# A change to a kernel

A Trainium2 kernel in Tile. Each change is traced through the code before it is run; then its result is given, and at the end why.

## The inputs

From the reference program:

~~~python
D_MODEL = 1024
BATCH = 1
SEQ = 512
DEPTH = 2
N_EVEN = (DEPTH + 1) // 2
N_ODD = DEPTH // 2
RMS_EPS = 1e-6
A_HEADS = 8
A_KV_HEADS = 2
A_HEAD_DIM = 64
A_WINDOW = 128
B_HEADS = 4
B_KEY_DIM = 64
B_VAL_DIM = 128
B_GATE_RANK = 16
B_GATE_TAU = 16.0
B_CHUNK = 64
C_HEADS = 8
C_HEAD_DIM = 128
C_BLOCK = 256
C_TOPK = 3
C_ROW_BLOCK = 128
REL_BUCKETS = 32
REL_MAX_DIST = 128
REL_HEADS = 8
MOE_GROUPS = 4
MOE_EXPERTS_PER_GROUP = 8
MOE_EXPERTS = MOE_GROUPS * MOE_EXPERTS_PER_GROUP
MOE_TOPK = 2
MOE_HIDDEN = 512
MOE_ROW_BLOCK = 128
EVEN_SPLITS = (A_HEADS * A_HEAD_DIM, A_KV_HEADS * A_HEAD_DIM, A_KV_HEADS * A_HEAD_DIM,
               B_HEADS * B_KEY_DIM, B_HEADS * B_KEY_DIM, B_HEADS * B_VAL_DIM,
               B_HEADS * B_VAL_DIM, B_GATE_RANK)
EVEN_IN = sum(EVEN_SPLITS)
EVEN_MIX = A_HEADS * A_HEAD_DIM + B_HEADS * B_VAL_DIM
ODD_MIX = C_HEADS * C_HEAD_DIM
kernel_name = 'hybrid_swa_gla_moba_hmoe_block'
_drawn_inputs = setup_inputs
def setup_inputs(seed: int = 0) -> dict:
    key = jax.random.key(seed)
    ks = iter(jax.random.split(key, 32))
    D = D_MODEL
    def nrm(shape, s):
        return jax.random.normal(next(ks), shape, jnp.float32) * s
    return {
        'x': nrm((BATCH, SEQ, D), 1.0),
        'c': nrm((BATCH, D), 1.0),
        'rel_bias': nrm((REL_BUCKETS, REL_HEADS), 0.5),
        'ada_w': nrm((DEPTH, D, 6 * D), 0.5 * D ** -0.5),
        'ada_b': nrm((DEPTH, 6 * D), 0.02),
        'norm1_w': 1.0 + nrm((DEPTH, D), 0.05),
        'norm2_w': 1.0 + nrm((DEPTH, D), 0.05),
        'even_w_in': nrm((N_EVEN, D, EVEN_IN), D ** -0.5),
        'even_w_out': nrm((N_EVEN, EVEN_MIX, D), EVEN_MIX ** -0.5),
        'a_q_norm': 1.0 + nrm((N_EVEN, A_HEAD_DIM), 0.05),
        'a_k_norm': 1.0 + nrm((N_EVEN, A_HEAD_DIM), 0.05),
        'a_sinks': nrm((N_EVEN, A_HEADS), 0.5),
        'b_gate_up': nrm((N_EVEN, B_GATE_RANK, B_HEADS * B_KEY_DIM), B_GATE_RANK ** -0.5),
        'b_gate_bias': nrm((N_EVEN, B_HEADS * B_KEY_DIM), 0.1),
        'b_out_norm': 1.0 + nrm((N_EVEN, B_VAL_DIM), 0.05),
        'odd_w_in': nrm((N_ODD, D, 3 * ODD_MIX), D ** -0.5),
        'odd_w_out': nrm((N_ODD, ODD_MIX, D), ODD_MIX ** -0.5),
        'c_q_norm': 1.0 + nrm((N_ODD, C_HEAD_DIM), 0.05),
        'c_k_norm': 1.0 + nrm((N_ODD, C_HEAD_DIM), 0.05),
        'moe_w_group': nrm((DEPTH, D, MOE_GROUPS), D ** -0.5),
        'moe_b_group': nrm((DEPTH, MOE_GROUPS), 0.01),
        'moe_w_expert': nrm((DEPTH, D, MOE_EXPERTS), D ** -0.5),
        'moe_b_expert': nrm((DEPTH, MOE_EXPERTS), 0.01),
        'moe_w1': nrm((DEPTH, MOE_EXPERTS, D, MOE_HIDDEN), D ** -0.5),
        'moe_w3': nrm((DEPTH, MOE_EXPERTS, D, MOE_HIDDEN), D ** -0.5),
        'moe_w2': nrm((DEPTH, MOE_EXPERTS, MOE_HIDDEN, D), MOE_HIDDEN ** -0.5),
    }
def setup_inputs(seed=0):
    import zlib
    import numpy as np
    out = dict(_drawn_inputs(seed))
    spreads = {}
    factors = {'a_q_norm': 8.0,
     'a_k_norm': 7.074,
     'a_sinks': 46.208,
     'b_gate_bias': 4.244,
     'b_out_norm': 4.119,
     'c_q_norm': 8.0,
     'c_k_norm': 8.0,
     'moe_b_group': 8.0,
     'moe_b_expert': 7.882}
    for name, (base, spread) in spreads.items():
        noise = np.random.default_rng([zlib.crc32(name.encode()), seed]).standard_normal(out[name].shape)
        drawn = base * np.exp(spread * noise) if base else spread * noise
        out[name] = jnp.asarray(drawn.astype(out[name].dtype))
    for name, factor in factors.items():
        out[name] = (out[name] * factor).astype(out[name].dtype)
    return out
~~~

## The kernel

This version passes the check below. Parts that the changes do not touch are left out, as marked.

~~~python
from contextlib import ExitStack
from collections import deque
import concourse.bass as bass
import concourse.tile as tile
from concourse import mybir
from concourse._compat import with_exitstack
F32 = mybir.dt.float32
F32R = mybir.dt.float32r
BF16 = mybir.dt.bfloat16
I32 = mybir.dt.int32
AF = mybir.ActivationFunctionType
OP = mybir.AluOpType
AX = mybir.AxisListType
DRAM = bass.MemoryType.DRAM
PSUM = bass.MemoryType.PSUM
P = 128
D = 1024
T = 512
KT = D // P
NT = T // P
E = 32
WIN = 64
HID = 512
NEG = -1.0e30
BIG = 4096.0
GSPLIT = 2
COMB = ((), (), (), (0,), (1,), (2,), (3,), (4,))
class Ring:
    def __init__(self, nc):
        self.nc = nc
        self.free = deque()
        self.pending = deque()
        self.loaded = {}
        self.where = {}
    def add(self, tiles, kind):
        for t in tiles:
            self.free.append((t, kind))
        self.pump()
    def drop(self, kind):
        self.free = deque(f for f in self.free if f[1] != kind)
        assert all(v[1] != kind for v in self.loaded.values())
    def push(self, key, fill, kinds="AB"):
        self.pending.append((key, fill, kinds))
    def pump(self):
        while self.pending:
            key, fill, kinds = self.pending[0]
            slot = next((f for f in self.free if f[1] in kinds), None)
            if slot is None:
                return
            self.free.remove(slot)
            self.pending.popleft()
            fill(slot[0])
            self.loaded[key] = slot
    def get(self, key):
        self.pump()
        return self.loaded[key][0]
    def done(self, key):
        self.free.append(self.loaded.pop(key))
        self.pump()
@with_exitstack
def tile_hybrid_block(ctx, tc, a, out, stop=None, dbg=None):
    nc = tc.nc
    V, S, G, PE, SP = nc.vector, nc.scalar, nc.gpsimd, nc.tensor, nc.sync
    def pool(stack, name, bufs=1, side="left", space=None):
        kw = dict(name=name, bufs=bufs)
        if space is not None:
            kw["space"] = space
        else:
            kw["side"] = side
            kw["reuse_waits"] = "tile"
        return stack.enter_context(tc.tile_pool(**kw))
# ... lines 72 to 75 left out
    cf = cst.tile([P, 544], F32, name="cf")
    ident, umat, slotrow, down32, jmat = cf[:, 0:128], cf[:, 128:256], cf[:, 256:384], cf[:, 384:416], cf[:, 416:544]
    x_t = cst.tile([P, NT, D], F32, name="x")
    ones = cst.tile([P, P], F32, name="ones")
    V.memset(ones, 1.0)
    onesb = cst.tile([P, P], BF16, name="onesb")
    V.memset(onesb, 1.0)
    trib = cst.tile([P, P], BF16, name="trib")
    sinkb = cst.tile([P, 8], F32, name="sinkb")
    farb = cst.tile([P, 8], F32, name="farb")
    wr = cst.tile([P, KT, 36], F32, name="wr")
    br = cst.tile([P, 36], F32, name="br")
    def load_small():
        G.dma_start(sinkb, a["a_sinks"][0:1, :].broadcast_to([P, 8]))
        G.dma_start(farb, a["rel_bias"][31:32, :].broadcast_to([P, 8]))
    def load_router(l):
        S.dma_start(wr[:, :, 0:4], a["moe_w_group"][l].rearrange("(k p) g -> p k g", p=P))
        S.dma_start(wr[:, :, 4:36], a["moe_w_expert"][l].rearrange("(k p) g -> p k g", p=P))
        S.dma_start(br[:, 0:4], a["moe_b_group"][l:l + 1, :].broadcast_to([P, 4]))
        S.dma_start(br[:, 4:36], a["moe_b_expert"][l:l + 1, :].broadcast_to([P, 32]))
    cols = cst.tile([P, 45], F32, name="cols")
    adabc = cst.tile([P, 96], F32, name="adabc")
    cond = cst.tile([P, KT], F32, name="cond")
    qk_e = cst.tile([P, 1], F32, name="qk_e")
    qk_o = cst.tile([P, 1], F32, name="qk_o")
    base = cst.tile([P, 1], F32, name="base")
    mcol = [[cst.tile([P, KT], F32, name=f"mc{l}_{j}") for j in range(4)] for l in range(2)]
    g2r = cst.tile([P, 512], F32, name="g2r")
    r2 = cst.tile([P, NT], F32, name="r2")
    lgt = cst.tile([P, NT, 36], F32, name="lgt")
    vbias = dram.tile([8, 768], F32, name="vbias")
    ring, aring = Ring(nc), Ring(nc)
    NA, NC, NB = 3, 2, 9
    slots_c = []
    def q_ada_cols(j, c):
        def fill(t):
            SP.dma_start(
                t.rearrange("p (k c) -> p k c", k=8),
                a["ada_w"][0, :, 1024 * j + 256 * c:1024 * j + 256 * c + 256].rearrange("(k p) c -> p k c", p=P))
        ring.push(("adac", j, c), fill, "CTA")
    ada = deque()
    def q_ada(l, j):
        for k in range(KT):
            def fill(t, k=k):
                SP.dma_start(t, a["ada_w"][l, 128 * k:128 * k + 128, 1024 * j:1024 * j + 1024])
            aring.push((l, j, k), fill, "C")
            ada.append((l, j, k))
    def q_cols(key, w, c0, n):
        kk = 2048 // n
        for i in range(KT // kk):
            def fill(t, i=i):
                SP.dma_start(
                    t.rearrange("p (k c) -> p k c", k=kk),
                    w[128 * kk * i:128 * kk * (i + 1), c0:c0 + n].rearrange("(k p) c -> p k c", p=P))
            yield (key, i), fill
    def q_wout(l):
        for i in range(4):
            def fill(t, i=i):
                tv = t.rearrange("p (k c) -> p k c", k=2)
                if l == 0 and i < 2:
                    w = a["even_w_out"][0]
                    for kv in range(2):
                        r = kv * 256 + 128 * i
                        SP.dma_start(tv[kv * 64:kv * 64 + 64, :, :],
                                     w[r:r + 128, :].rearrange("(k p) c -> p k c", p=64))
                else:
                    w = a["even_w_out"][0] if l == 0 else a["odd_w_out"][0]
                    SP.dma_start(tv, w[256 * i:256 * i + 256, :].rearrange("(k p) c -> p k c", p=P))
# ... lines 144 to 146 left out
            def fill(t, i=i):
                tv = t.rearrange("p (k m c) -> p k m c", k=2, m=2)
                for m, w in enumerate((a["moe_w1"], a["moe_w3"])):
                    SP.dma_start(tv[:, :, m, :],
                                 w[l, e, 256 * i:256 * i + 256, :].rearrange("(k p) c -> p k c", p=P))
            ring.push(("w13", l, e, i), fill, "ABC")
        for i in range(2):
            def fill(t, i=i):
                SP.dma_start(t.rearrange("p (k c) -> p k c", k=2),
                             a["moe_w2"][l, e, 256 * i:256 * i + 256, :].rearrange("(k p) c -> p k c", p=P))
            ring.push(("w2", l, e, i), fill, "ABC")
    def q_list(items):
        for it in items:
            ring.push(it[0], it[1], "A")
# ... lines 161 to 180 left out
    def rsqrt(sm, ss, n, inv, tag, out=None):
        v = sm.tile([P, n], F32, name=f"rv_{tag}")
        y = sm.tile([P, n], F32, name=f"ry_{tag}")
        t = sm.tile([P, n], F32, name=f"rt_{tag}")
        V.tensor_scalar(v, ss, inv, 1e-6, op0=OP.mult, op1=OP.add)
        S.activation(t, v, AF.Ln)
        S.activation(y, t, AF.Exp, scale=-0.5)
        V.scalar_tensor_tensor(t, y, -0.5, y, op0=OP.mult, op1=OP.mult)
        V.tensor_tensor(t, t, v, OP.mult)
        r = y if out is None else out
        V.scalar_tensor_tensor(r, t, 1.5, y, op0=OP.add, op1=OP.mult)
        return r
    acc_of, g1_of = {}, []
    def scale_col(l, j, m, k0, n):
        n0 = 8 + (0 if j == 1 else 16) + 8 * l + k0
        V.scalar_tensor_tensor(m, m, 1.0, cols[:, n0:n0 + n], op0=OP.add, op1=OP.mult)
    def ada_cols(tmp, ps, condb, quart, j, c):
        key = ("adac", j, c)
        w = ring.get(key).rearrange("p (k c) -> p k c", k=8)
        acc = tmp.tile([P, 256], F32, name="adac", bufs=2)
        if j == 1:
            p = ps.tile([P, 512], F32, name="pa")
# ... lines 203 to 212 left out
        p = ps.tile([P, 512], F32, name="pa")
# ... lines 214 to 219 left out
    def ada_step(tmp, ps, n=1):
        for _ in range(n):
# ... lines 222 to 226 left out
            if k == 0:
                rows = [tmp.tile([1, 512], F32, name="adarow", bufs=2) for _ in range(2 * (j in (2, 5)))]
                for h, row in enumerate(rows):
                    S.dma_start(row, a["ada_b"][lm:lm + 1, 1024 * j + 512 * h:1024 * j + 512 * h + 512])
                acc_of[lm, j] = tmp.tile([P, D], F32, name="adaacc"), rows
# ... lines 232 to 239 left out
            if j in (2, 5):
                p = None
                for h in range(2):
                    hs = slice(512 * h, 512 * h + 512)
                    if j == 2 or h == 0:
                        p = ps.tile([P, 512], F32, name="pa")
# ... lines 246 to 252 left out
            else:
                p = ps.tile([P, 512], F32, name="pa")
# ... lines 255 to 261 left out
    def transpose_to(ps, blocks, name="pa"):
        t = ps.tile([P, 512], F32, name=name)
        for i, b in enumerate(blocks):
            PE.transpose(t[:, 128 * i:128 * i + 128], b, ident)
        return t
    for l in range(2):
        s1, s2 = "left", "right"
        with ExitStack() as att:
            hp = pool(att, f"hT{l}", side=s2)
            hTh = hp.tile([P, KT, T], F32R, name=f"hTh{l}")
            hTl = hp.tile([P, KT, T], F32R, name=f"hTl{l}")
# ... lines 273 to 276 left out
            g1_of.append(com.tile([P, D], F32, name="g1"))
            def split_w(src, flat=True):
                hi = com.tile([P, 512], F32R, name="whi", bufs=2)
                lo = com.tile([P, 512], F32R, name="wlo", bufs=2)
                S.copy(hi, src)
                G.tensor_tensor(lo, src, hi.bitcast(F32), OP.subtract)
                return hi, lo
            def proj_tok(key, n_ada):
                banks = [ppP.tile([P, 512], F32, name="pp") for _ in range(NT)]
# ... lines 286 to 296 left out
            def proj_T(get, m, n_ada):
                bank = ppP.tile([P, 512], F32, name="pp")
                for q in range(2):
                    hi = com.tile([P, 4, 128], F32R, name="whi", bufs=2)
                    lo = com.tile([P, 4, 128], F32R, name="wlo", bufs=2)
# ... lines 302 to 311 left out
            def head_norm(src, nh, hd, dst):
                sq = com.tile([P, 512], F32, name="sq", bufs=2)
                S.activation(sq[:, 0:nh * hd], src, AF.Square)
                st = sm.tile([P, nh], F32, name=f"st{nh}")
                V.tensor_reduce(st, sq[:, 0:nh * hd].rearrange("p (h d) -> p h d", h=nh), axis=AX.X, op=OP.add)
                r = rsqrt(sm, st, nh, 1.0 / hd, f"h{nh}")
                V.tensor_tensor(dst, src.rearrange("p (h d) -> p h d", h=nh),
                                r.unsqueeze(2).broadcast_to([P, nh, hd]), OP.mult)
            def fetch_raw(bank):
                raw = com.tile([P, 512], F32, name="raw", bufs=2)
                S.copy(raw, bank)
                return raw
            if l == 0:
                per = pool(att, "per0", side=s1)
                oAh = per.tile([P, 4, T], F32R, name="oAh")
                oAl = per.tile([P, 4, T], F32R, name="oAl")
                vb = per.tile([P, NT, 512], F32, name="vb")
                kbT = per.tile([P, 2, T], F32, name="kbT")
                qbT = per.tile([P, 2, T], F32, name="qbT")
                kd = per.tile([P, NT, 256], F32, name="kd")
                dec = per.tile([P, 2, 8], F32, name="dec")
                wab = per.tile([P, KT, 16], F32, name="wab")
            else:
                qkp = pool(att, "qk1", side=s2)
                per = pool(att, "per1", side=s1)
                qg1 = qkp.tile([P, 4, T], F32, name="qg1")
                kg1 = qkp.tile([P, 4, T], F32, name="kg1")
                oA = [per.tile([P, 4, T], F32R, name=f"o{n}") for n in ("Ah", "Al")]
                strip1 = per.tile([P, 4, 256], F32, name="strip1")
            with ExitStack() as ln:
                tmp = pool(ln, f"lnt{l}", side=s1)
                if l == 0:
                    rowsb = tmp.tile([45, P], F32, name="rowsb")
                    SP.dma_start(rowsb, a["ROWS"])
                    SP.dma_start(cf, a["CF"][:, 0:544])
                    condb = tmp.tile([P, KT, 32], F32, name="condb")
                    quart = tmp.tile([P, 1], F32, name="quart")
                    S.dma_start(quart, a["CF"][:, 672:673])
                    adabr = tmp.tile([96, P], F32, name="adabr")
# ... lines 351 to 353 left out
                    slots_c += [wA.tile([P, 2048], F32, name=f"wC{i}") for i in range(NC)]
                    slots_a = [wA.tile([P, 2048], F32, name=f"wA{i}") for i in range(NA)]
                    ring.add(slots_c, "C")
                    ring.add([tmp.tile([P, 2048], F32, name=f"wT{i}") for i in range(2)], "T")
                    ring.add(slots_a, "A")
                    cf2 = tmp.tile([P, 128], F32, name="cf2")
                    G.dma_start(cf2, a["CF"][:, 544:672])
                    relb = tmp.tile([33, 8], F32, name="relb")
# ... lines 362 to 365 left out
                    p = ppA.tile([P, 512], F32, name="pa")
                    PE.transpose(p[:, 0:45], rowsb, ident[0:45, 0:45])
                    V.tensor_copy(cols, p[:, 0:45])
                    e8 = sm.tile([P, KT], F32, name="e8")
# ... lines 370 to 374 left out
                    p = ppA.tile([P, 512], F32, name="pa")
# ... lines 376 to 379 left out
                ss = sm.tile([P, NT], F32, name="ss")
                xn = tmp.tile([P, NT, D], F32, name="xn")
# ... lines 382 to 393 left out
                for k in range(KT):
# ... lines 395 to 398 left out
                    t = tmp.tile([P, T], F32, name="ht", bufs=2)
# ... lines 400 to 405 left out
                if l == 0:
                    for h in range(2):
                        hs = slice(384 * h, 384 * h + 384)
                        cb = com.tile([33, 512], F32, name="raw", bufs=2)
                        G.dma_start(cb[:, 0:384], a["CB"][:, hs])
                        p = ppA.tile([P, 512], F32, name="pa")
                        PE.matmul(p[0:8, 0:384], relb, cb[:, 0:384], start=True, stop=True)
                        vrow = com.tile([8, 512], F32, name="sq", bufs=2)
# ... lines 414 to 428 left out
            def add_out(banks, i, c2, eng):
                cs = slice(512 * c2, 512 * c2 + 512)
                yt = com.tile([P, 512], F32, name="sq", bufs=2)
                V.tensor_tensor(yt, banks, g1_of[l][:, cs], OP.mult)
                eng.tensor_tensor(x_t[:, i, cs], x_t[:, i, cs], yt, OP.add)
            def out_a(c2, oh, ol):
                banks = [ppP.tile([P, 512], F32, name="pp") for _ in range(NT)]
# ... lines 436 to 448 left out
            def split_wout():
                for k in range(4):
                    w = ring.get(("wo", l, 2 + k // 2)).rearrange("p (k c) -> p k c", k=2)[:, k % 2, :]
                    hi, lo = whf[:, 1024 * k:1024 * k + 1024], wlf[:, 1024 * k:1024 * k + 1024]
                    S.copy(hi, w)
                    G.tensor_tensor(lo, w, hi.bitcast(F32), OP.subtract)
                    if k % 2 == 1:
                        ring.done(("wo", l, 2 + k // 2))
            def out_b(i, oh, ol):
                ts = slice(128 * i, 128 * i + 128)
                banks = [ppP.tile([P, 512], F32, name="pp") for _ in range(2)]
                for c2 in range(2):
                    for k in range(4):
                        cs = slice(1024 * k + 512 * c2, 1024 * k + 512 * c2 + 512)
                        for o_, wf, st_, sp_ in ((oh, whf, k == 0, False), (oh, wlf, False, False),
                                                 (ol, whf, False, k == 3)):
                            PE.matmul(banks[c2], o_[:, k, ts], wf[:, cs], start=st_, stop=sp_)
                    add_out(banks[c2], i, c2, V)
            sc2, sh2 = mcol[l][2], mcol[l][3]
            def fold_router():
                t = com.tile([P, KT, 36], F32, name="sq", bufs=2)
                V.tensor_tensor(t, wr, sh2.unsqueeze(2).broadcast_to([P, KT, 36]), OP.mult)
                p = ppA.tile([P, 512], F32, name="pa")
                for k in range(KT):
                    PE.matmul(p[:, 0:36], ones, t[:, k, :], start=(k == 0), stop=(k == KT - 1))
                V.tensor_tensor(br, p[:, 0:36], br, OP.add)
                V.tensor_tensor(wr, wr, sc2.unsqueeze(2).broadcast_to([P, KT, 36]), OP.mult)
            def norm2(tmp, i):
                junk = tmp.tile([P, D], F32, name="xn2")
                ss = sm.tile([P, 1], F32, name="ss2")
# ... lines 479 to 481 left out
                for q in range(2):
                    t = com.tile([P, 4, 128], F32, name=("raw", ("stg", "pt")[l])[q], bufs=2 + l * q)
# ... lines 484 to 486 left out
                p = ppA.tile([P, 512], F32, name="pa")
# ... lines 488 to 490 left out
            def flip_strip(dst, kind, h0, hk):
                vba = vbias[:]
                S.dma_start(hk, bass.AP(tensor=vba.tensor, offset=vba.offset + 384 * kind + 768 * h0,
                                        ap=[[1, 128], [768, 2], [1, 256]]))
                p = ppA.tile([P, 512], F32, name="pa")
                PE.matmul(p, jmat, hk, start=True, stop=True)
                S.copy(dst, p.rearrange("p (h c) -> p h c", h=2))
            if l == 0:
                sq_ = ExitStack()
                per2 = pool(sq_, "swq", side=s1)
                qT = per2.tile([P, 4, T], F32, name="qT")
                kT = per2.tile([P, T], F32, name="kT")
                va = per2.tile([P, NT, 128], F32, name="va")
# ... lines 504 to 517 left out
                with ExitStack() as g1s:
                    gp = pool(g1s, "gla", side=s1)
                    guprow = gp.tile([17, 256], F32, name="guprow")
                    S.dma_start(guprow[0:16, :], a["b_gate_up"][0])
                    S.dma_start(guprow[16:17, :], a["b_gate_bias"][0:1, :])
                    abT = gp.tile([17, T], F32, name="abT")
                    V.memset(abT, 1.0)
                    la = gp.tile([P, NT, 256], F32, name="la")
                    eb = [gp.tile([P, T], F32, name=f"eb{q}") for q in range(2)]
                    kdT = gp.tile([P, 8, 64], F32, name="kdT")
                    b = proj_T(lambda q: wab[:, 4 * q:4 * q + 4, :], 16, 1)
                    V.tensor_copy(abT[0:16, :], b[0:16, :])
                    for i in range(NT):
                        p = ppA.tile([P, 512], F32, name="pa")
                        PE.matmul(p[:, 0:256], abT[:, 128 * i:128 * i + 128], guprow, start=True, stop=True)
                        az = com.tile([P, 512], F32, name="sq", bufs=2)[:, 0:256]
# ... lines 534 to 537 left out
                    for pr in range(2):
                        p = ppA.tile([P, 512], F32, name="pa")
# ... lines 540 to 552 left out
                for i in range(NT):
                    raw = fetch_raw(banks[i])
                    stg = com.tile([P, 4, 2, 64], F32, name="stg", bufs=2)
# ... lines 556 to 559 left out
                with ExitStack() as sw:
                    swp = pool(sw, "swa", side=s1)
                    strip = swp.tile([P, 8, 256], F32, name="strip")
                    for h0 in range(0, 8, 2):
                        hk = swp.tile([P, 2, 2, 256], F32, name="lg", bufs=3)
                        flip_strip(strip[:, h0:h0 + 2, :], 0, h0, hk[:, 0])
                    sink2 = sinkb.rearrange("p (v a b) -> p a v b", v=2, a=2)
                    def swa_a(g2, n):
                        k0 = 0 if n == 0 else 128
                        nk = 128 + k0
                        pk = [ppA.tile([P, 512], F32, name="pa") for _ in range(2)]
                        lg = swp.tile([P, 2, 2, 256], F32, name="lg", bufs=3)
                        m4 = sm.tile([P, 4], F32, name="m4")
                        den = sm.tile([P, 4], F32, name="den")
                        es = sm.tile([P, 4], F32, name="es")
# ... lines 575 to 603 left out
                    def swa_b(g2, n, lg):
                        nb = 1 if n == 0 else 2
                        pt = swp.tile([P, 2, 2, 256], F32, name="pt", bufs=2)
# ... lines 607 to 611 left out
                        po = ppA.tile([P, 512], F32, name="pa")
# ... lines 613 to 634 left out
                srb = gp.tile([P, 4, T], F32, name="srb")
                st = gp.tile([P, 8, 2, 128], F32, name="state")
# ... lines 637 to 640 left out
                for c in range(7):
                    i, r0 = c // 2, 64 * (c % 2)
                    p = ppA.tile([P, 512], F32, name="pa")
# ... lines 644 to 652 left out
                for hh in range(4):
                    def get(q, hh=hh):
                        return ring.get(("rb", q)).rearrange("p (k c) -> p k c", k=4)[:, :, 128 * hh:128 * hh + 128]
                    b = proj_T(get, 128, 1)
                    s1t = com.tile([P, 512], F32, name="sq", bufs=2)
# ... lines 658 to 664 left out
                oBh = op_.tile([P, 4, T], F32R, name="oBh")
                oBl = op_.tile([P, 4, T], F32R, name="oBl")
                at_of, stg_of = {}, {}
                def gla_a(i):
                    ts = slice(128 * i, 128 * i + 128)
                    at = at_of[i] = gp.tile([P, 4, 128], F32, name="at", bufs=2)
                    pa2 = [ppA.tile([P, 512], F32, name="pa") for _ in range(2)]
                    for hh in range(4):
                        pr, od = hh // 2, hh % 2
                        PE.matmul(pa2[od][:, 128 * pr:128 * pr + 128], kbT[64 * od:64 * od + 64, pr, ts],
                                  qbT[64 * od:64 * od + 64, pr, ts], start=True, stop=True)
                    for od in range(2):
                        V.tensor_tensor(at[:, od::2, :], pa2[od][:, 0:256].rearrange("p (h q) -> p h q", h=2),
                                        umat.unsqueeze(1).broadcast_to([P, 2, 128]), OP.mult)
                def gla_b(i):
                    at = at_of.pop(i)
                    stg = stg_of[i] = com.tile([P, 4, 128], F32, name="stg", bufs=2)
                    for od in range(2):
                        po = ppA.tile([P, 512], F32, name="pa")
# ... lines 684 to 696 left out
                def gla_c(i):
                    ts = slice(128 * i, 128 * i + 128)
                    stg = stg_of.pop(i)
                    p = transpose_to(ppA, [stg[:, hh] for hh in range(4)])
                    ob = com.tile([P, 4, 128], F32, name="sq", bufs=2)
                    V.tensor_tensor(ob, p.rearrange("p (h t) -> p h t", h=4), srb[:, :, ts], OP.mult)
                    S.copy(oBh[:, :, ts], ob)
                    V.tensor_tensor(oBl[:, :, ts], ob, oBh[:, :, ts].bitcast(F32), OP.subtract)
# ... lines 705 to 735 left out
            else:
                g0 = ExitStack()
                g0p = pool(g0, "g0", side=s1)
                vts = [g0p.tile([P, NT, 512], F32, name="vt0")]
                qg = [g0p.tile([P, 4, T], F32, name="qg0"), qg1]
                kg = [g0p.tile([P, 4, T], F32, name="kg0"), kg1]
                strips = [g0p.tile([P, 4, 256], F32, name="strip0"), strip1]
                oT = [oA]
                def prep_strip(g):
                    for h0 in range(0, 4, 2):
                        hk = com.tile([P, 512], F32, name="lg", bufs=3)
                        flip_strip(strips[g][:, h0:h0 + 2, :], 1, 4 * g + h0,
                                   hk.rearrange("p (h c) -> p h c", h=2))
                def qk_proj(j, g):
                    banks = proj_tok(("o", j, g), 0 if j == g == 0 else 1)
                    for i in range(NT):
                        raw = fetch_raw(banks[i])
                        rv = raw.rearrange("p (h d) -> p h d", h=4)
                        head_norm(raw, 4, 128, rv)
                        p = transpose_to(ppA, [rv[:, hh] for hh in range(4)]).rearrange("p (h t) -> p h t", h=4)
                        ts = slice(128 * i, 128 * i + 128)
                        if j == 0:
                            V.tensor_scalar(qg[g][:, :, ts], p, qk_o, None, op0=OP.mult)
                        else:
                            S.copy(kg[g][:, :, ts], p)
                def v_proj(g):
                    banks = proj_tok(("o", 2, g), 1)
                    for i in range(NT):
                        S.copy(vts[g][:, i, :], banks[i])
                def unit_a(g, i, hh):
                    nk = 128 * (i + 1)
                    p = ppA.tile([P, 512], F32, name="pa")
                    PE.matmul(p[:, 0:nk], qg[g][:, hh, 128 * i:128 * i + 128], kg[g][:, hh, 0:nk], start=True, stop=True)
                    lg = com.tile([P, 512], F32, name="lg", bufs=3)
                    m1 = sm.tile([P, 1], F32, name="m1")
                    nf, h = max(nk - 256, 0), 4 * g + hh
                    if nf:
                        m0 = sm.tile([P, 1], F32, name="m0")
# ... lines 774 to 778 left out
                    dn = sm.tile([P, 1], F32, name="dn")
# ... lines 780 to 783 left out
                def unit_b(g, i, hh, lg):
                    nk = 128 * (i + 1)
                    pt = com.tile([P, 512], F32, name="pt", bufs=3)
                    p = transpose_to(ppA, [lg[:, 128 * j:128 * j + 128] for j in range(i + 1)])
                    S.copy(pt[:, 0:nk], p[:, 0:nk])
                    po = ppA.tile([P, 512], F32, name="pa")
# ... lines 790 to 796 left out
                def units(g, i):
                    last = None
                    for hh in range(4):
                        lg = unit_a(g, i, hh)
                        if last is not None:
                            unit_b(*last)
                        last = (g, i, hh, lg)
                    unit_b(*last)
# ... lines 805 to 819 left out
                vts.append(g1p.tile([P, NT, 512], F32, name="vt1"))
                oB = [g1p.tile([P, 4, T], F32R, name=f"o{n}") for n in ("Bh", "Bl")]
# ... lines 822 to 846 left out
        h2h = h2p.tile([P, NT, D], F32R, name=f"h2h{l}")
        h2l = h2p.tile([P, NT, D], F32R, name=f"h2l{l}")
        wB = pool(moe, f"wB{l}", side=s1)
        ring.add([wB.tile([P, 2048], F32, name=f"wB{l}_{i}") for i in range(NB)], "B")
        tiles = ((0, 1, 2, 3), (3, 2, 1, 0))[l]
        mk_ = pool(moe, f"mk{l}", side=s1)
        rd = mk_.tile([P, NT, E], F32, name="rd")
        gd = mk_.tile([P, NT, E], F32, name="gd")
        cnt = mk_.tile([1, E], I32, name="cnt")
        with ExitStack() as rt:
            rp = pool(rt, f"rt{l}", side=s1)
            ps = pool(rt, f"rtp{l}", bufs=2, space=PSUM)
            def rtile(shape, name, dt=F32):
                return rp.tile([P] + shape, dt, name=name)
            def bc(ap, n):
                return ap.unsqueeze(2).broadcast_to([P, NT, n])
            for i in tiles:
                S.activation(h2h[:, i, :], x_t[:, i, :], AF.Identity, scale=r2[:, i:i + 1])
                if i != tiles[3]:
                    t = rp.tile([P, D], F32, name="hx", bufs=2)
                    S.activation(t, x_t[:, i, :], AF.Identity, scale=r2[:, i:i + 1])
                    G.tensor_tensor(h2l[:, i, :], t, h2h[:, i, :].bitcast(F32), OP.subtract)
            def first_max(src, n, tag):
                m = rtile([NT], f"m_{tag}")
                V.tensor_reduce(m, src, axis=AX.X, op=OP.max)
                w = rtile([NT, n], f"w_{tag}")
                V.tensor_tensor(w, src, bc(m, n), OP.is_equal)
                V.tensor_tensor(w, w, down32[:, 0:n].unsqueeze(1).broadcast_to([P, NT, n]), OP.mult)
                f = rtile([NT], f"f_{tag}")
                V.tensor_reduce(f, w, axis=AX.X, op=OP.max)
                V.tensor_tensor(w, w, bc(f, n), OP.is_equal)
                return m, w
            gl_ = lgt[:, :, 0:4]
            gm, goh = first_max(gl_, 4, "g")
            V.tensor_scalar(goh, goh, -NEG, NEG, op0=OP.mult, op1=OP.add)
            ml = rtile([NT, E], "ml")
            V.tensor_tensor(ml.rearrange("p t (g e) -> p t g e", g=4),
                            lgt[:, :, 4:36].rearrange("p t (g e) -> p t g e", g=4),
                            goh.unsqueeze(3).broadcast_to([P, NT, 4, 8]), OP.add)
            v1, mk1 = first_max(ml, E, "1")
            V.scalar_tensor_tensor(ml, mk1, 2 * NEG, ml, op0=OP.mult, op1=OP.add)
# ... lines 888 to 890 left out
            pr_ = ps.tile([P, NT, E], F32, name="prk")
            for i in range(NT):
                for i2_ in range(i + 1):
                    PE.matmul(pr_[:, i, :], trib if i2_ == i else onesb, mkb[:, i2_, :], start=(i2_ == 0), stop=(i2_ == i))
            pc = ps.tile([P, E], F32, name="pcn")
            for i in range(NT):
                PE.matmul(pc, onesb, mkb[:, i, :], start=(i == 0), stop=(i == NT - 1))
            md = rtile([NT, E], "md")
            V.tensor_scalar(md, mkb, BIG, -BIG, op0=OP.mult, op1=OP.add)
            V.tensor_tensor(rd, pr_, md, OP.add)
            V.tensor_copy(cnt, pc[0:1, :])
            ge = rtile([NT, 4], "ge")
            tc.keep_in_program_order(V.tensor_tensor(ge, gl_, bc(gm, 4), OP.subtract))
            S.activation(ge, ge, AF.Exp)
            pg = rtile([NT], "pg")
            V.tensor_reduce(pg, ge, axis=AX.X, op=OP.add)
            V.reciprocal(pg, pg)
            ex = rtile([NT], "ex")
            tc.keep_in_program_order(V.tensor_tensor(ex, v2, v1, OP.subtract))
            S.activation(ex, ex, AF.Exp)
            g_1 = rtile([NT], "g_1")
# ... lines 912 to 919 left out
        if stop == f"route_{l}":
            dbg(rd.rearrange("p i e -> p (i e)"), 0, 128)
            dbg(gd.rearrange("p i e -> p (i e)"), 1, 128)
            return
        ps = pool(moe, f"mps{l}", bufs=1, space=PSUM)
        mt = pool(moe, f"mt{l}", side=s2)
        mu = pool(moe, f"mu{l}", side=s2)
        def select(rdx, m, tag):
            sel = (mu if tag else mt).tile([P, NT, m], F32R, name=f"sel{tag}")
            ne = m // WIN
            V.tensor_tensor(sel.rearrange("p i (e s) -> p i e s", e=ne),
                            slotrow[:, 0:m].rearrange("p (e s) -> p e s", e=ne).unsqueeze(1).broadcast_to([P, NT, ne, WIN]),
                            rdx.unsqueeze(3).broadcast_to([P, NT, ne, WIN]), OP.is_equal)
            return sel
        def gather(sel, m, h, psn):
            cs = slice(512 * h, 512 * h + 512)
            p = ps.tile([P, 512], F32, name=psn, bufs=1)
            for i in range(NT):
                PE.matmul(p[0:m], sel[:, i, :], h2h[:, i, cs], start=(i == 0), stop=False)
                PE.matmul(p[0:m], sel[:, i, :], h2l[:, i, cs], start=False, stop=(i == NT - 1))
                yield p
        def modulate(dst, src, kk, eng):
            if eng is S:
                S.activation(dst, src, AF.Identity, scale=sc2[:, kk:kk + 1], bias=sh2[:, kk:kk + 1])
            else:
                V.tensor_scalar(dst, src, sc2[:, kk:kk + 1], sh2[:, kk:kk + 1], op0=OP.mult, op1=OP.add)
        def flip_rows(xg, xT, q):
            p = ps.tile([P, 512], F32, name="tr", bufs=2)
            for k in range(4):
                PE.transpose(p[:, 128 * k:128 * k + 128], xg[:, 512 * q + 128 * k:512 * q + 128 * k + 128], ident)
            for k in range(4):
                modulate(xT[:, 4 * q + k, :], p[:, 128 * k:128 * k + 128], 4 * q + k, (V, S)[k % 2])
        def flip_sel(sel, m, psn, nb, tag):
            p = ps.tile([P, 512], F32, name=psn, bufs=nb)
            for i in range(NT):
                PE.transpose(p[0:m, 128 * i:128 * i + 128], sel[:, i, :].bitcast(F32), ident)
            s2s = []
            for ee in range(m // WIN):
                t = (mu if tag else mt).tile([P, T], F32R, name=f"s2{tag}", bufs=1 if tag else 4)
                S.copy(t[0:64], p[64 * ee:64 * ee + 64])
                V.tensor_copy(t[64:128], p[64 * ee:64 * ee + 64])
                s2s.append(t)
            return s2s
        def stage1_k(e, p, xT, off, k):
            w = ring.get(("w13", l, e, k // 2)).rearrange("p (k m c) -> p k m c", k=2, m=2)
            for h in range(2):
                PE.matmul(p[64 * h:64 * h + 64, :], xT[:, k, off:off + 64], w[:, k % 2, :, 256 * h:256 * h + 256],
                          start=(k == 0), stop=(k == KT - 1), skip_group_check=True)
        def act(p, tag):
            gt = mu.tile([P, 256], F32, name=tag)
            S.activation(gt, p[:, 0:256], AF.Silu)
            V.tensor_tensor(gt, gt, p[:, 256:512], OP.mult)
            return gt
        def flip_hidden(gt, psn, nb):
            p = ps.tile([P, 512], F32, name=psn, bufs=nb)
            for c2 in range(2):
                PE.transpose(p[:, 128 * c2:128 * c2 + 128], gt[:, 128 * c2:128 * c2 + 128], ident)
            gT = mu.tile([P, 2, 128], F32, name="gT")
            S.copy(gT, p[:, 0:256].rearrange("p (c s) -> p c s", c=2))
            return gT
        def stage2(e, gT, psn, between={}, low=(G, V)):
            py = ps.tile([P, 512], F32, name=psn, bufs=1)
            for kt in range(4):
                for do in between.get(kt, ()):
                    do()
                w = ring.get(("w2", l, e, kt // 2)).rearrange("p (k c) -> p k c", k=2)
                for h in range(2):
                    PE.matmul(py[64 * h:64 * h + 64, :], gT[:, kt % 2, 64 * (kt // 2):64 * (kt // 2) + 64],
                              w[:, kt % 2, 512 * h:512 * h + 512], start=(kt == 0), stop=(kt == 3),
                              skip_group_check=True)
            yt = mu.tile([P, 512], F32, name="ytm")
            V.tensor_tensor(yt, py, g2r, OP.mult)
            y2 = mu.tile([P, 2, 512], F32R, name="y2", bufs=2)
            for h in range(2):
                hs, ls = slice(64 * h, 64 * h + 64), slice(64 - 64 * h, 128 - 64 * h)
                S.copy(y2[hs, h, :], yt[hs])
                low[h].tensor_tensor(y2[ls, h, :], yt[hs], y2[hs, h, :].bitcast(F32), OP.subtract)
            return y2
        def combine(e, s2, y2, j, psn, nb, tmp=None):
            i, h = j // 2, j % 2
            p = ps.tile([P, 512], F32, name=psn, bufs=nb)
            PE.matmul(p, s2[:, 128 * i:128 * i + 128], y2[:, h, :], start=True, stop=True)
            xs = x_t[:, i, 512 * h:512 * h + 512]
            if tmp is None:
                V.scalar_tensor_tensor(xs, p, gd[:, i, e:e + 1], xs, op0=OP.mult, op1=OP.add)
            else:
                t = mu.tile([P, 512], F32, name=tmp)
                S.activation(t, p, AF.Identity, scale=gd[:, i, e:e + 1])
                G.tensor_tensor(xs, xs, t, OP.add)
        ready, part = {}, {}
        def prep_a(pr):
            sel = select(rd[:, :, 2 * pr:2 * pr + 2], 128, "")
            xg = mt.tile([P, D], F32, name="xg")
            part[pr] = (sel, xg)
        def prep_x(pr):
            ready[pr] = [mt.tile([P, KT, 128], F32, name="xT"), None]
        def prep_s(pr):
            ready[pr][1] = flip_sel(part[pr][0], 128, "tr", 2, "")
        def overflow(e, cv):
            V.memset(base, float(WIN))
            with tc.For_i(1, (cv + (WIN - 1)) // WIN):
                rdw = mu.tile([P, NT], F32, name="rdw")
                V.tensor_scalar(rdw, rd[:, :, e], base, None, op0=OP.subtract)
                sel = select(rdw.unsqueeze(2), WIN, "o")
                xgo = mu.tile([P, 512], F32, name="ytm")
                for h, (psn, eng) in enumerate((("ov", V.tensor_copy), ("py", S.copy))):
                    for p in gather(sel, WIN, h, psn):
                        pass
                    eng(xgo[64 * h:64 * h + 64], p[0:64])
                xTo = mu.tile([P, 512], F32, name="xTo").rearrange("p (k s) -> p k s", k=KT)
                p = ps.tile([P, 512], F32, name="cmb", bufs=2)
                for k in range(4):
                    PE.transpose(p[:, 128 * k:128 * k + 128], xgo[:, 128 * k:128 * k + 128], ident)
                for h in range(2):
                    for k in range(4):
                        modulate(xTo[:, 4 * h + k, :], p[:, 128 * k + 64 * h:128 * k + 64 * h + 64], 4 * h + k, (V, S)[k % 2])
                po = ps.tile([P, 512], F32, name="ov", bufs=1)
                for k in range(KT):
                    stage1_k(e, po, xTo, 0, k)
                gto = act(po, "gto")
                s2o = flip_sel(sel, WIN, "cmb", 2, "o")[0]
                y2o = stage2(e, flip_hidden(gto, "py", 1), "ov", low=(V, V))
                for j in (0, 2, 4, 6, 1, 3, 5, 7):
                    combine(e, s2o, y2o, j, "cmb", 2, {4: "xTo", 3: "ytm"}.get(j))
                V.tensor_scalar(base, base, float(WIN), None, op0=OP.add)
        with tc.manual_schedule():
            prep_a(0)
            prep_x(0)
            sel, xg = part[0]
            for h in range(2):
                hs = slice(512 * h, 512 * h + 512)
                i = tiles[3]
                V.scalar_tensor_tensor(h2l[:, i, hs], x_t[:, i, hs], r2[:, i:i + 1], h2h[:, i, hs].bitcast(F32),
                                       op0=OP.mult, op1=OP.subtract)
                for p in gather(sel, 128, h, ("gat", "ov")[h]):
                    pass
                S.copy(xg[:, hs], p)
            for h in range(2):
                flip_rows(xg, ready[0][0], h)
            pend = None
            for e in range(E):
# ... lines 1061 to 1065 left out
                p = ps.tile([P, 512], F32, name="h13", bufs=1)
                for k in range(KT):
                    stage1_k(e, p, xT, 64 * odd, k)
                    if pend is not None:
                        for j in COMB[k]:
                            combine(*pend, j, "cmb", 2)
                gt = act(p, "gt")
                if e == 0:
                    prep_s(0)
                    s2s = ready[0][1]
                cv = nc.values_load(cnt[0:1, e:e + 1], min_val=0, max_val=T)
                with tc.If(cv > WIN):
                    overflow(e, cv)
                for i in range(4):
                    ring.done(("w13", l, e, i))
                between = {1: [], 2: [], 3: []}
                if pend is not None:
                    between = {kt: [lambda j=j, pd=pend: combine(*pd, j, "cmb", 2) for j in (4 + kt,)] for kt in (1, 2, 3)}
                if more:
                    sel, xg = part[pr + 1]
                    it = gather(sel, 128, odd, "gat")
                    for _ in range(GSPLIT):
                        next(it)
                    gT = flip_hidden(gt, "tr", 2)
                    for pg in it:
                        pass
                    if odd:
                        S.copy(xg[:, 512:1024], pg)
                        prep_x(pr + 1)
                        for q in range(2):
                            between[q + 1].append(lambda q=q: flip_rows(xg, ready[pr + 1][0], q))
                    else:
                        V.tensor_copy(xg[:, 0:512], pg)
                else:
                    gT = flip_hidden(gt, "tr", 2)
                y2 = stage2(e, gT, "py", between, (G, V) if more or not odd else (V, V))
                if more and odd:
                    prep_s(pr + 1)
                    part.pop(pr + 1)
                for i in range(2):
                    ring.done(("w2", l, e, i))
                pend = (e, s2s[odd], y2)
            if l == 0:
                S.preload_act_table_set("natural_log_exp_and_others")
            for j in range(8):
                combine(*pend, j, "cmb", 2)
        ring.drop("B")
        ring.drop("C")
# ... lines 1114 to 1117 left out
def _consts():
# ... lines 1119 to 1131 left out
    for h in range(2):
        for m in range(384):
# ... lines 1134 to 1137 left out
            if d < 16:
                b = d
            else:
                b = min(16 + int(np.log(f(d) / f(16)) / f(math.log(8.0)) * f(16)), 31)
            cb[b, 384 * h + m] = 1.0
    return {"CF": cfm, "CB": cb}
def _rows(inputs):
    import numpy as np
    v = {n: np.asarray(inputs[n]) for n in ("c", "norm1_w", "norm2_w", "a_q_norm", "a_k_norm", "b_out_norm",
                                            "c_q_norm", "c_k_norm")}
    return np.concatenate([v["c"].reshape(8, 128), v["norm1_w"].reshape(16, 128), v["norm2_w"].reshape(16, 128),
                           np.tile(v["a_q_norm"], 2), np.tile(v["a_k_norm"], 2), v["b_out_norm"], v["c_q_norm"],
                           v["c_k_norm"]])
_INS = ['x', 'c', 'rel_bias', 'ada_w', 'ada_b', 'norm1_w', 'norm2_w', 'even_w_in', 'even_w_out', 'a_q_norm',
        'a_k_norm', 'a_sinks', 'b_gate_up', 'b_gate_bias', 'b_out_norm', 'odd_w_in', 'odd_w_out', 'c_q_norm',
        'c_k_norm', 'moe_w_group', 'moe_b_group', 'moe_w_expert', 'moe_b_expert', 'moe_w1', 'moe_w3', 'moe_w2']
def kernel(**inputs):
# ... lines 1155 to 1162 left out
    for name, v in host.items():
        arrays[f"in_{name}"] = v
        aps[name] = nc.dram_tensor(f"in_{name}", v.shape, mybir.dt.from_np(v.dtype), kind="ExternalInput").ap()
    o = nc.dram_tensor("out_0", (1, T, D), F32, kind="ExternalOutput").ap()
# ... lines 1167 to 1171 left out
~~~

## The check

Each version is built for the chip and then run in the instruction-level simulator with its race detector on. The run must end, and the outputs must be finite and agree with the reference within bounds. A version can fail by a data race, a semaphore race, a deadlock, NaN or inf, wrong values, a read of memory that it has not written, or a refusal by the build. The simulator fills memory that was never written with NaN and refuses most reads of bytes that still belong to an earlier tile. Tile gives a tile its slot at its first write; tiles of one tag take their slots in the order in which the code first writes them, while other ready work may be reordered; a deadlock over slots is found when the kernel is built.

## Change 1, to the kernel above

~~~diff
--- before.py
+++ after.py
@@ -1015,33 +1015,37 @@
             ready[pr] = [mt.tile([P, KT, 128], F32, name="xT"), None]
         def prep_s(pr):
             ready[pr][1] = flip_sel(part[pr][0], 128, "tr", 2, "")
+        def window(e, first):
+            rdw = mu.tile([P, NT], F32, name="rdw")
+            V.tensor_scalar(rdw, rd[:, :, e], first, None, op0=OP.subtract)
+            sel = select(rdw.unsqueeze(2), WIN, "o")
+            xgo = mu.tile([P, 512], F32, name="ytm")
+            for h, (psn, eng) in enumerate((("ov", V.tensor_copy), ("py", S.copy))):
+                for p in gather(sel, WIN, h, psn):
+                    pass
+                eng(xgo[64 * h:64 * h + 64], p[0:64])
+            xTo = mu.tile([P, 512], F32, name="xTo").rearrange("p (k s) -> p k s", k=KT)
+            p = ps.tile([P, 512], F32, name="cmb", bufs=2)
+            for k in range(4):
+                PE.transpose(p[:, 128 * k:128 * k + 128], xgo[:, 128 * k:128 * k + 128], ident)
+            for h in range(2):
+                for k in range(4):
+                    modulate(xTo[:, 4 * h + k, :], p[:, 128 * k + 64 * h:128 * k + 64 * h + 64], 4 * h + k, (V, S)[k % 2])
+            po = ps.tile([P, 512], F32, name="ov", bufs=1)
+            for k in range(KT):
+                stage1_k(e, po, xTo, 0, k)
+            gto = act(po, "gto")
+            s2o = flip_sel(sel, WIN, "cmb", 2, "o")[0]
+            y2o = stage2(e, flip_hidden(gto, "py", 1), "py", low=(V, V))
+            for n, j in enumerate((0, 2, 4, 6, 1, 3, 5, 7)):
+                combine(e, s2o, y2o, j, *(("cmb", 2), ("cmb", 2), ("ov", 1))[n % 3], tmp={4: "xTo", 3: "ytm"}.get(j))
         def overflow(e, cv):
-            V.memset(base, float(WIN))
-            with tc.For_i(1, (cv + (WIN - 1)) // WIN):
-                rdw = mu.tile([P, NT], F32, name="rdw")
-                V.tensor_scalar(rdw, rd[:, :, e], base, None, op0=OP.subtract)
-                sel = select(rdw.unsqueeze(2), WIN, "o")
-                xgo = mu.tile([P, 512], F32, name="ytm")
-                for h, (psn, eng) in enumerate((("ov", V.tensor_copy), ("py", S.copy))):
-                    for p in gather(sel, WIN, h, psn):
-                        pass
-                    eng(xgo[64 * h:64 * h + 64], p[0:64])
-                xTo = mu.tile([P, 512], F32, name="xTo").rearrange("p (k s) -> p k s", k=KT)
-                p = ps.tile([P, 512], F32, name="cmb", bufs=2)
-                for k in range(4):
-                    PE.transpose(p[:, 128 * k:128 * k + 128], xgo[:, 128 * k:128 * k + 128], ident)
-                for h in range(2):
-                    for k in range(4):
-                        modulate(xTo[:, 4 * h + k, :], p[:, 128 * k + 64 * h:128 * k + 64 * h + 64], 4 * h + k, (V, S)[k % 2])
-                po = ps.tile([P, 512], F32, name="ov", bufs=1)
-                for k in range(KT):
-                    stage1_k(e, po, xTo, 0, k)
-                gto = act(po, "gto")
-                s2o = flip_sel(sel, WIN, "cmb", 2, "o")[0]
-                y2o = stage2(e, flip_hidden(gto, "py", 1), "ov", low=(V, V))
-                for j in (0, 2, 4, 6, 1, 3, 5, 7):
-                    combine(e, s2o, y2o, j, "cmb", 2, {4: "xTo", 3: "ytm"}.get(j))
-                V.tensor_scalar(base, base, float(WIN), None, op0=OP.add)
+            window(e, float(WIN))
+            with tc.If(cv > 2 * WIN):
+                V.memset(base, 2.0 * WIN)
+                with tc.For_i(2, (cv + (WIN - 1)) // WIN):
+                    window(e, base)
+                    V.tensor_scalar(base, base, float(WIN), None, op0=OP.add)
         with tc.manual_schedule():
             prep_a(0)
             prep_x(0)
~~~

### Trace

1. The diff, in order.
 - A new helper `window(e, first)` holds the old loop body. It touches SBUF tags `rdw`, `selo`, `ytm`, `xTo`, `gto`, `s2o`, `gT`, `y2` and PSUM tags `ov`, `py`, `cmb`.
 - `rdw` subtracts `first`, either a float or the `[P,1]` tile `base`.
 - `stage2` gets psn `"py"` instead of `"ov"`.
 - `combine` alternates `cmb`, `cmb`, `ov` by `n % 3`.
 - `overflow` runs one window straight, then `If(cv > 2 * WIN)` with `V.memset(base, 2.0 * WIN)` and `For_i(2, ...)`.

2. Which ranks are covered? With WIN = 64, the bound is n = (cv + 63) // 64.
 - cv = 65: n = 2. The straight window subtracts 64.0, and the inner If is skipped.
 - cv = 128: n = 2. The straight window covers the second 64, and 128 > 128 is false.
 - cv = 129: n = 3. The loop runs index 2 once with base 128.
 - cv = 512: n = 8. The loop runs 2 to 7, six trips, with base 128, 192, ..., 448.
 - The old loop ran 1 to n-1 with base 64 upward, so the set of windows is identical and none is repeated.

3. Is the operand legal? `V.tensor_scalar(rdw, rd[:, :, e], first, None, op0=OP.subtract)` with a float is an instruction immediate. The Trainium skill's VectorE page says a scalar operand is an fp32 immediate or a [P, 1] operand. 64.0 equals what the old memset put in `base`, so the comparison in `select` sees the same values. With `base`, the writer is `V.memset(base, 2.0 * WIN)` before the loop and the increment at the end of each trip, both under the name that is read. Being ordinary tile accesses, read-after-write and write-after-read on `base` are ordered by the generated waits. An earlier expert's increment cannot leak in, because the memset precedes every loop inside the same If.

4. PSUM tags and banks. The names are `gat` 1, `ov` 1, `tr` 2, `h13` 1, `cmb` 2 and `py` 1: eight banks of 2 KiB, all 16 KiB per partition. The change adds no tag and no larger bufs, so the total stays at eight.

5. Does `py` block itself with bufs=1? The holders in one window, in order, are:
 - gather h=1, last read by `eng(xgo[64 * h:64 * h + 64], p[0:64])`;
 - the transposes of `flip_hidden(gto, "py", 1)`, last read by `S.copy(gT, ...)`;
 - `stage2`'s `py`, last read by `V.tensor_tensor(yt, py, g2r, OP.mult)`.
 Python evaluates the `flip_hidden` argument before `stage2` allocates, so the copy to `gT` is already issued. The third holder's matmuls read `gT` anyway, so they follow that copy by data. No holder waits on a later instruction. The outer `stage2(e, gT, "py", ...)` comes after the If, and the previous expert's `py` was read in its own stage2.

6. Does `ov` block itself? Its holders are gather h=0 (read by V), then `po` (read by `act` through `p[:, 0:256]` and `p[:, 256:512]`), then combine n=2 and n=5. At n=2, j is 4 with tmp `xTo`; at n=5, j is 3 with tmp `ytm`. Both are read by `S.activation(t, p, ...)`. The n=5 matmul waits for the n=2 activation, which waits only for the `xTo` slot. The old `xTo` tile's readers are the stage-1 matmuls, long issued. The `ytm` slot was held by `xgo`, then stage2's `yt`; `yt`'s readers are the copies and subtracts that make `y2`, before any combine. All edges point backwards.

7. Does `cmb` change? Combines n = 0, 1, 3, 4, 6, 7 use two banks in turn, each read by the V `scalar_tensor_tensor`, since tmp is None there. Each combine covers a distinct j, so its `x_t` slice is distinct. Slices also touched by the pending expert's earlier combines are tracked on `x_t`. The matmul has start=True over the whole 512 columns, so stale `has_written` bits in `ov` or `py` cannot add. In `stage2` the two h halves write partitions 0–63 and 64–127, different quadrants, so one half's start does not clear the other's bits; `py` in place of `ov` changes only the bank.

8. Is the call well formed? `combine(e, s2o, y2o, j, *(...)[n % 3], tmp=...)` unpacks psn and nb, then passes the keyword; the indexing binds before the star. `("ov", 1)` agrees with bufs=1 elsewhere.

9. Does `y2`, bufs=2, deadlock? At `overflow(e)`, `pend` still holds y2(e-1), because the combines for j = 5, 6, 7 are issued in `between`, after the If. Call its slot A. The straight window's `y2o` takes B. The loop's `y2o` is a third tile of the tag. A frees only after the If, so taking A would be a cycle. B's last readers are the eight combine matmuls of the straight window, all written before the inner If. Slots come from a pool of free ones, and B is the one free then. A strict rotation would want A; nothing printed shows rotation. On later trips the body reuses its own slot, as the old loop did. This closes on free-pool allocation, with some residue.

10. Are other tags live across the If? `gt` has its own name, distinct from `gto`. `gT` of the outer path is made afterwards. `s2` sits in `mt` with 4 buffers and is not used by the window, whose `s2o` and `selo` have one buffer each, released by the window's combines and by its transposes and gather. In the loop they are released likewise before the next trip.

11. Does the ring misbehave with two copies of the code? `ring.get(("w13", ...))` and `ring.get(("w2", ...))` may pump on the first call. No `ring.done` lies within `overflow`, so the second copy finds no new free slot and emits no fill inside the loop. `w13` is returned only after the If, by `ring.done(("w13", l, e, i))`.

12. Nested control flow: If, then If, then For_i, on the same `cv` loaded before. The old form was If with For_i. A window tile last read outside the loop and reused inside resembles the outer `ytm` handed to the old loop, with waits generated by Tile. No hand-made semaphore is added.

13. Weighing. Values, operands, banks and coverage all close. The riskiest new access is the third `y2` tile in the loop while y2(e-1) is held; it closes on slot B, freed by the straight window's last combine. A build-time slot cycle there is the only named alternative, and it is merely possible. The forecast is that the version should pass.

Verdict before the run: it passes the check (chance of passing: 77 in 100).

### Result

The version deadlocked.

~~~text
DeadlockException: Deadlock detected!
Tile y2_3341 (needed by I-3257, BassTileConditionalBlock from kernel.py::1081) is waiting for a slot of tag 'y2' (without tag= or offset=, a tile's tag is its name) of pool 'mu0' (bufs=2); only 1 of that tag's slots is held (by y2_3199), but this control-flow block can't start until as many are free as its body uses.
If the tiles on a line above must be live at the same time, raise bufs= for their tag or give some of them another tag.
  line 1171, in kernel: with tile.TileContext(nc) as tc:
~~~

## Trying a fix

The message says that the conditional block I-3257, opened at line 1081 by `with tc.If(cv > WIN):`, needs as many free `y2` slots as its body uses. `y2_3199` holds one of the two: at that point `pend` still carries the previous expert's `y2`, whose last combines come after the block. The old body had one `y2` tile. Change 1 calls `window` at two places in `overflow`, each reaching `mu.tile` in `stage2`, so the body has two, and `y2_3341` is one of them. Two slots are asked for and one is free. Step 9 expected the second tile to take over the first one's slot; the block's entry count does not grant that. A repair must leave one `y2` tile in the body. A new tag or a third buffer would add 4 KiB per partition, so both windows should share one tile.

~~~diff
--- before.py
+++ after.py
@@ -978,5 +978,5 @@
             S.copy(gT, p[:, 0:256].rearrange("p (c s) -> p c s", c=2))
             return gT
-        def stage2(e, gT, psn, between={}, low=(G, V)):
+        def stage2(e, gT, psn, between={}, low=(G, V), y2=None):
             py = ps.tile([P, 512], F32, name=psn, bufs=1)
             for kt in range(4):
@@ -990,5 +990,6 @@
             yt = mu.tile([P, 512], F32, name="ytm")
             V.tensor_tensor(yt, py, g2r, OP.mult)
-            y2 = mu.tile([P, 2, 512], F32R, name="y2", bufs=2)
+            if y2 is None:
+                y2 = mu.tile([P, 2, 512], F32R, name="y2", bufs=2)
             for h in range(2):
                 hs, ls = slice(64 * h, 64 * h + 64), slice(64 - 64 * h, 128 - 64 * h)
@@ -1016,5 +1017,5 @@
         def prep_s(pr):
             ready[pr][1] = flip_sel(part[pr][0], 128, "tr", 2, "")
-        def window(e, first):
+        def window(e, first, y2o):
             rdw = mu.tile([P, NT], F32, name="rdw")
             V.tensor_scalar(rdw, rd[:, :, e], first, None, op0=OP.subtract)
@@ -1037,13 +1038,14 @@
             gto = act(po, "gto")
             s2o = flip_sel(sel, WIN, "cmb", 2, "o")[0]
-            y2o = stage2(e, flip_hidden(gto, "py", 1), "py", low=(V, V))
+            stage2(e, flip_hidden(gto, "py", 1), "py", low=(V, V), y2=y2o)
             for n, j in enumerate((0, 2, 4, 6, 1, 3, 5, 7)):
                 combine(e, s2o, y2o, j, *(("cmb", 2), ("cmb", 2), ("ov", 1))[n % 3], tmp={4: "xTo", 3: "ytm"}.get(j))
         def overflow(e, cv):
-            window(e, float(WIN))
+            y2o = mu.tile([P, 2, 512], F32R, name="y2", bufs=2)
+            window(e, float(WIN), y2o)
             with tc.If(cv > 2 * WIN):
                 V.memset(base, 2.0 * WIN)
                 with tc.For_i(2, (cv + (WIN - 1)) // WIN):
-                    window(e, base)
+                    window(e, base, y2o)
                     V.tensor_scalar(base, base, float(WIN), None, op0=OP.add)
         with tc.manual_schedule():
~~~

The body now has one `y2` tile, as the old one did, so the free slot suffices beside `y2_3199`. Each window rewrites all of `y2o`, and the rewrite waits for the earlier combine matmuls, so values stay. No bytes are added. `cmb`, the other two-slot tag in the body, has no tile held across the block. The remaining risk is a tile born in the outer If and rewritten in the nested loop, or another block count that this fault hid. Chance of passing: 77 in 100.

The patched version passed the check.

The pass confirms that one `y2` tile per `overflow` body meets the block's count; no chip ran it, and no hunk was tested alone. The patch cures the fault for the check and keeps the straight window and the rotating combine banks. "A repair must leave one `y2` tile in the body" was too strict: the message also offers more `bufs` or another tag, at the cost in bytes named there. The two windows share one buffer: the second window's writes to `y2o` wait for the first one's combine matmuls. No other printed place needs mending.

## Why change 1 failed

The passing kernel was protected because its loop body made only one `y2` tile. With `y2o` shared, the second window's overwrite is an ordinary write-after-read that Tile orders.

On a chip. The build stops while the instructions are being ordered, so no program exists and nothing reaches a chip.

The trace in hindsight. Step 9 reached the right place and closed it wrongly. It counted three tiles of the tag, with slot A held by `pend`, and then wrote "Slots come from a pool of free ones, and B is the one free then."

That asked only whether a slot would be free when the third tile was written. The message makes the reckoning at the outer block's start, where the number that the whole body uses has to be free.

The printed code gave the count: two `stage2` calls in one `overflow`, `bufs=2`, and `combine(*pd, j, "cmb", 2)` queued after the If. Since the contents of an If are scheduled as one unit, those combines cannot come forward into it.

Step 12 passed the nesting as much like the old If with For_i, without comparing how many `y2` tiles each body makes. Step 13 repeated the slot B argument.

To carry over. When a change adds tiles to the body of a control-flow block, count for each tag the slots the whole outer block may now use (at most the tiles it makes, and no more than `bufs`: the repair still makes several `ytm` tiles with one slot), add the slots held across it by readers written after it, and compare with `bufs`; by the message, slots must be free when the block starts.
